# A change to a kernel

A Trainium2 kernel in Tile. Each change is traced through the code before it is run; then its result is given, and at the end why.

## The inputs

From the reference program:

~~~python
D_MODEL = 1024
BATCH = 1
SEQ = 512
DEPTH = 2
BLOCK = 128
RET_HEADS = 4
RET_DIM = 128
SB_HEADS = 8
SB_DIM = 64
DIFF_HEADS = 8
DIFF_DIM = 64
REL_BUCKETS = 32
REL_MAX_DIST = 128
D_FF = 2816
CONV_W = 3
ALPHA = (2 * DEPTH) ** 0.25
BETA = (8 * DEPTH) ** -0.25
LN_EPS = 1e-5
ROPE_BASE = 10000.0
RET_W = RET_HEADS * RET_DIM
SB_W = SB_HEADS * SB_DIM
EVEN_IN = 4 * RET_W + 3 * SB_W
EVEN_SPLITS = [RET_W, 2 * RET_W, 3 * RET_W, 4 * RET_W, 4 * RET_W + SB_W, 4 * RET_W + 2 * SB_W]
DIFF_W = DIFF_HEADS * 2 * DIFF_DIM
ODD_IN = 3 * DIFF_W
N_EVEN = (DEPTH + 1) // 2
N_ODD = DEPTH // 2
DEPTH_2 = 1
MEM_LEN = 256
EPS = 1e-6
SSD_INNER = 2 * D_MODEL
SSD_HEAD_DIM = 64
SSD_HEADS = SSD_INNER // SSD_HEAD_DIM
SSD_GROUPS = 4
SSD_HPG = SSD_HEADS // SSD_GROUPS
SSD_STATE = 128
SSD_CONV = 5
SSD_CHUNK = 128
SSD_XBC = SSD_INNER + 2 * SSD_GROUPS * SSD_STATE
ATTN_HEAD_DIM = 64
ATTN_Q_HEADS = D_MODEL // ATTN_HEAD_DIM
ATTN_KV_HEADS = 4
ATTN_WINDOW = 128
ATTN_BLOCK = 128
def setup_inputs(seed=0):
    out = dict(first_inputs(seed))
    for name, value in second_inputs(seed + 1).items():
        if name != "x":
            out[name + "_2"] = value
    return out
def setup_inputs(seed=0):
    import zlib
    import numpy as np
    out = dict(_drawn_inputs(seed))
    spreads = {}
    factors = {'lam_q1': 8.0,
     'lam_q2': 2.918,
     'lam_k2': 4.496,
     'subln_g': 8.0,
     'conv_b': 4.76,
     'norm_mix_g_2': 3.53,
     'conv_b_2': 3.3,
     'ssd_norm_g_2': 5.574,
     'attn_sink_2': 64.0,
     'norm_xattn_g_2': 8.0,
     'norm_mem_g_2': 8.0,
     'norm_ffn_g_2': 4.266,
     'norm_final_g_2': 8.058,
     'd_skip_2': 8.0}
    for name, (base, spread) in spreads.items():
        noise = np.random.default_rng([zlib.crc32(name.encode()), seed]).standard_normal(out[name].shape)
        drawn = base * np.exp(spread * noise) if base else spread * noise
        out[name] = __import__('jax').numpy.asarray(drawn.astype(out[name].dtype))
    for name, factor in factors.items():
        out[name] = (out[name] * factor).astype(out[name].dtype)
    return out
~~~

## The kernel

This version passes the check below. Parts that the changes do not touch are left out, as marked.

~~~python
import math
from contextlib import ExitStack
import numpy as np
import concourse.bass as bass
import concourse.tile as tile
from concourse import mybir
from concourse._compat import with_exitstack
F32 = mybir.dt.float32
F32R = mybir.dt.float32r
AF = mybir.ActivationFunctionType
ALU = mybir.AluOpType
AX = mybir.AxisListType
PSUM = bass.MemoryType.PSUM
DRAM = bass.MemoryType.DRAM
P = 128
S = 512
NT = 4
D = 1024
DFF = 2816
KF = DFF // P
MEM = 256
NEG = -1.0e30
ALPHA = (2 * 2) ** 0.25
LN_EPS = 1e-5
RMS_EPS = 1e-6
LAM_INIT = 0.8 - 0.6 * math.exp(-0.3 * 1)
EXP_SET = "natural_log_exp_and_others"
Z0, XS0, B0, C0, DT0, Q0, KV0, GS0, GA0 = 0, 2048, 4096, 4608, 5120, 5184, 6208, 6720, 7744
LAT = {"rms": 3.0, "ln": 4.5, "lnrms": 7.5}
PASS = 0.216
def _layout(parts):
    at, out = 0, {}
    for name, n in parts:
        out[name] = (at, n)
        at += n
    return out, at
_CL, _CN = _layout(
    [
        ("ident", P),
        ("le", P),
        ("ge", P),
        ("onehot", 640),
        ("rows", 4),
        ("delta", 16),
        ("rope", NT * 64),
        ("half", 1),
    ]
)
def _t5_bucket(rel):
    n = np.maximum(rel, 0)
    nf = np.maximum(n, 1).astype(np.float32)
    large = 16 + (
        np.log(nf / np.float32(16)) / np.float32(math.log(128 / 16)) * np.float32(16)
    ).astype(np.int32)
    return np.where(n < 16, n, np.minimum(large, 31))
def _constants():
    c = np.zeros((P, _CN), np.float32)
    def put(name, a):
        at, n = _CL[name]
        c[: a.shape[0], at : at + n] = a
    i = np.arange(P)
    put("ident", np.eye(P, dtype=np.float32))
    le = (i[:, None] <= i[None, :]).astype(np.float32)
    put("le", le)
    put("ge", le.T)
    rel = 511 - np.arange(640)
    oh = np.zeros((33, 640), np.float32)
    oh[_t5_bucket(rel), np.arange(640)] = 1.0
    oh[:, rel < 0] = 0.0
    oh[32, rel < 0] = NEG
    put("onehot", oh)
    gi, kind, head = (i // 32) % 2, (i // 8) % 4, i % 8
    rows = np.zeros((P, 4), np.float32)
    for k in range(4):
        rows[:, k] = kind == k
    put("rows", rows)
    put("delta", ((gi * 8 + head)[:, None] == np.arange(16)[None]).astype(np.float32))
    t = np.arange(S, dtype=np.float32)
    inv = (np.float32(10000.0) ** (-np.arange(32, dtype=np.float32) / np.float32(32))).astype(np.float32)
    ang = (t[:, None] * inv[None]).astype(np.float32)
    rope = np.stack([np.cos(ang), np.sin(ang)], 1).astype(np.float32)
    put("rope", rope.reshape(NT, P, 64).transpose(1, 0, 2).reshape(P, NT * 64))
    put("half", np.full((P, 1), -0.5, np.float32))
    inv = (np.float32(10000.0) ** (-np.arange(0, 128, 2, dtype=np.float32) / np.float32(128))).astype(np.float32)
    ang = (t[:, None] * inv[None]).astype(np.float32)
    lg = np.log(1.0 - 2.0 ** (-5.0 - np.arange(4, dtype=np.float64)))
    qd = np.exp(lg[None] * (np.arange(S)[:, None] - 256.0))
    kd = np.exp(lg[None] * (256.0 - np.arange(S)[:, None])) * 128.0**-0.5
    cs = np.stack([np.cos(ang), np.sin(ang)], 1).astype(np.float64)
    ret = np.stack([cs[:, :, None] * qd[:, None, :, None], cs[:, :, None] * kd[:, None, :, None]], 1)
    k = np.arange(64)
    sel = np.zeros((64, 2, P), np.float32)
    for b in range(2):
        src = (i // 64) * 32 + (2 * b + gi) * 8 + head
        sel[:, b] = k[:, None] == src[None]
    return c, ret.astype(np.float32).reshape(S, 2 * 2 * 4 * 64), sel.reshape(64, 2 * P)
class Net:
    def __init__(self, ctx, tc, t):
        self.tc, self.nc, self.t = tc, tc.nc, t
        nc = self.nc
        pool = lambda name, bufs, **k: ctx.enter_context(tc.tile_pool(name=name, bufs=bufs, **k))
        self.cp = pool("cp", 1)
        self.wr = pool("wr", 2)
        self.wp = pool("wp", 4)
        self.t4p = pool("t4p", 4)
        self.sm = pool("sm", 4)
        self.mmp = pool("mmp", 4, space=PSUM)
        self.n = 0
        self.c = self.cp.tile([P, _CN], F32, name="consts")
        nc.scalar.dma_start(self.c[:, :P], t["consts"][:, :P])
        self.ident = self.con("ident")
        self.x = self.cp.tile([P, NT, D], F32, name="x")
        self.xh = self.cp.tile([P, 8, S], F32R, name="xh")
        self.xl = self.cp.tile([P, 8, S], F32R, name="xl")
        names = ("norm_mix_g_2", "norm_xattn_g_2", "norm_mem_g_2", "norm_ffn_g_2")
        self.gains = self.cp.tile([P, 4, 8], F32, name="gains")
        self.gain_of = {n: i for i, n in enumerate(names)}
        self.lanes = []
        self.ready = 0
        self.asked, self.raws, self.split_q, self.taken = [], [], [], 0
        self.loaded = 0
    def start(self):
        nc, t = self.nc, self.t
        for i in range(NT):
            if i == 2:
                self._load()
                self._load()
            nc.sync.dma_start(self.x[:, i], t["x"][0, i * P : (i + 1) * P])
        nc.scalar.dma_start(self.c[:, P:], t["consts"][:, P:])
        rows = self.t4((8, 4, P))
        for n, i in self.gain_of.items():
            nc.scalar.dma_start(rows[:, i], t[n][0].rearrange("(f p) -> f p", p=P))
        for i in range(NT):
            self.to_x(self.x[:, i], i, self.mmt)
            yield 0.9
        ps = self.mmt((P, 4, 8))
        for i in range(4):
            nc.tensor.transpose(ps[:, i], rows[:, i], self.ident[:8, :8])
        nc.vector.tensor_copy(self.gains, ps)
        yield 0.1
    def con(self, name, parts=P):
        at, n = _CL[name]
        return self.c[:parts, at : at + n]
    def nm(self, base):
        self.n += 1
        return f"{base}_{self.n}"
    def mmt(self, shape=(P, S)):
        return self.mmp.tile(list(shape), F32, tag="mm", name=self.nm("mm"))
    def t4(self, shape=(P, D), dt=F32):
        return self.t4p.tile(list(shape), dt, tag="t4", name=self.nm("t4"))
    def small(self, n, parts=P):
        tag, bufs = ("s8", 28) if n <= 8 else ("s24", 6)
        return self.sm.tile([parts, n], F32, tag=tag, bufs=bufs, name=self.nm("sm"))
    def run(self, main):
        now, main_at, cond = 0.0, 0.0, None
        main_live = True
        while True:
            pick = None
            for lane in self.lanes:
                if not lane["q"]:
                    continue
                if lane["cond"] is not None and lane["cond"]():
                    lane["cond"] = None
                if lane["cond"] is None and lane["at"] <= now:
                    pick = lane
                    break
            if pick is None and main_live:
                if cond is not None and cond():
                    cond = None
                if cond is None and main_at <= now:
                    pick = "main"
            if pick is None:
                waits = [l["at"] for l in self.lanes if l["q"] and l["cond"] is None]
                if main_live and cond is None:
                    waits.append(main_at)
                if not waits:
                    assert not main_live and not any(l["q"] for l in self.lanes), "stuck"
                    return
                now = max(now, min(waits))
                continue
            gen = main if pick == "main" else pick["q"][0]
            try:
                v = next(gen)
            except StopIteration:
                if pick == "main":
                    main_live = False
                else:
                    pick["q"].pop(0)
                continue
            if callable(v):
                if pick == "main":
                    cond = v
                else:
                    pick["cond"] = v
            elif v >= 0:
                now += v
            elif pick == "main":
                main_at = now - v
            else:
                pick["at"] = now - v
    def lane(self):
        lane = {"q": [], "at": 0.0, "cond": None}
        self.lanes.append(lane)
        return lane
    def ask_cols(self, w, c0, n=2):
        wide = int(P * n)
        each = min(wide, P)
        src = w[:, c0 : c0 + wide].rearrange("(k p) c -> p k c", p=P)
        cuts = [(slice(None), slice(None), slice(i, i + each)) for i in range(0, wide, each)]
        self.asked.append((src, [P, 8, wide], cuts, (8, each)))
    def ask_rows(self, w, k0, nk, c0):
        src = w[k0 * P : (k0 + nk) * P, c0 : c0 + S].rearrange("(k p) c -> p k c", p=P)
        self.asked.append((src, [P, nk, S], [(slice(None), slice(2 * i, 2 * i + 2)) for i in range(nk // 2)], (2, S)))
    def ask_toks(self, w, c0):
        self.ask_rows(w, 0, 4, c0)
        self.ask_rows(w, 4, 4, c0)
    def _load(self):
        src, shape, cuts, form = self.asked[self.loaded]
        raw = self.wr.tile(shape, F32, tag="wraw", name=self.nm("wraw"))
        self.nc.sync.dma_start(raw, src)
        self.raws.extend((raw[c], form) for c in cuts)
        self.loaded += 1
    def _split(self):
        nc = self.nc
        raw, (a, b) = self.raws.pop(0)
        hi = self.wp.tile([P, a * b], F32R, tag="whi", name=self.nm("whi"))
        lo = self.wp.tile([P, a * b], F32R, tag="wlo", name=self.nm("wlo"))
        v = lambda x: x.rearrange("p (a b) -> p a b", a=a)
        nc.scalar.activation(v(hi), raw, AF.Copy)
        nc.vector.tensor_tensor(v(lo), raw, v(hi.bitcast(F32)), ALU.subtract)
        self.split_q.append((v(hi), v(lo)))
    def take(self, n=1, ahead=2):
        while len(self.split_q) < n + ahead:
            while len(self.raws) < 4 and self.loaded < len(self.asked):
                self._load()
            if not self.raws:
                break
            self._split()
        while len(self.raws) < 3 and self.loaded < len(self.asked):
            self._load()
        out, self.split_q = self.split_q[:n], self.split_q[n:]
        assert len(out) == n
        return out
    def mm3(self, out, ah, al, bh, bl, first, last):
        mm = self.nc.tensor.matmul
        mm(out, al, bh, start=first, stop=False)
        mm(out, ah, bl, start=False, stop=False)
        mm(out, ah, bh, start=False, stop=last)
    def evac2(self, ps, hi, lo):
        self.nc.scalar.activation(hi, ps, AF.Copy)
        self.nc.vector.tensor_tensor(lo, ps, hi.bitcast(F32), ALU.subtract)
    def feat(self, piece, xs=None, cols=slice(0, S), ps=None, n=S):
        hi, lo = piece
        if xs is None:
            xs = [(self.xh[:, k], self.xl[:, k]) for k in range(8)]
        ps = self.mmt((P, n)) if ps is None else ps
        for k, (h, l) in enumerate(xs):
            self.mm3(ps[:, cols], hi[:, k], lo[:, k], h[:, cols], l[:, cols], k == 0, k == 7)
        return ps
    def feats_by_half(self, n):
        pieces = self.take(n)
        out = [self.mmt() for _ in range(n)]
        for h in range(2):
            yield lambda: self.ready >= 2 * h + 2
            for p, ps in zip(pieces, out):
                self.feat(p, cols=slice(256 * h, 256 * h + 256), ps=ps)
                yield 12 * PASS
        return out
    def toks(self, evac, nt=NT, xs=None, wait=False, hold=None):
        xh, xl = (self.xh, self.xl) if xs is None else xs
# ... lines 271 to 283 left out
    def bcast(self, vec):
        g = self.t4()
        self.nc.scalar.dma_start(g, vec.partition_broadcast(P))
        return g
    def rsqrt(self, out, in_, scale, eps):
        nc = self.nc
        n = in_.shape[-1]
        v = self.small(n)
        nc.vector.tensor_scalar(v, in_, scale, eps, ALU.mult, ALU.add)
        nc.gpsimd.tensor_tensor(out, v, self.con("half").to_broadcast([P, n]), ALU.pow)
    def to_feat(self, src, t, xh, xl, ps_tile, gain=None):
        nc = self.nc
        ts = slice(t * P, (t + 1) * P)
        for h in range(2):
            ps = ps_tile((P, 4, P))
            ks = slice(4 * h, 4 * h + 4)
            for k in range(4):
# ... lines 301 to 305 left out
            for k in range(4):
# ... lines 307 to 309 left out
                nc.vector.scalar_tensor_tensor(xl[:, f, ts], ps[:, k], g, xh[:, f, ts].bitcast(F32), ALU.mult, ALU.subtract)
    def to_x(self, src, t, ps_tile, gain=None):
        assert self.ready == t
        self.to_feat(src, t, self.xh, self.xl, ps_tile, gain)
        self.ready = t + 1
    def ask_out(self, w, order):
        groups = [order[i : i + 2] for i in range(0, len(order), 2)]
        for h in range(2):
            for g in groups:
                if len(g) == 2 and g[1] == g[0] + 1:
                    self.ask_rows(w, 2 * g[0], 4, h * S)
                else:
                    for a in g:
                        self.ask_rows(w, 2 * a, 2, h * S)
    def out_proj(self, y, order, scale, norm, tail=2, conds=None):
        nc, tc = self.nc, self.tc
        self.ready = 0
        def mms(acc, t, a, piece):
            hi, lo = piece
            ts = slice(t * P, (t + 1) * P)
            for j in range(2):
                yh, yl = y[2 * a + j]
                self.mm3(
                    acc, yh[:, ts], yl[:, ts], hi[:, j], lo[:, j],
                    a == order[0] and j == 0, a == order[-1] and j == 1,
                )
        def add(acc, t, h):
            xt = self.x[:, t, h * S : (h + 1) * S]
            if scale == 1.0:
                nc.vector.tensor_tensor(xt, acc, xt, ALU.add)
            else:
                nc.vector.scalar_tensor_tensor(xt, xt, scale, acc, ALU.mult, ALU.add)
            norm.half(t, h)
        with tc.tile_pool(name=self.nm("accp"), bufs=4, space=PSUM, reuse_waits="tile") as accp:
            acct = lambda shape=(P, S): accp.tile(list(shape), F32, tag="acc", name=self.nm("acc"))
# ... lines 345 to 371 left out
class LayerNorm:
    def __init__(self, net, g, b, out=None):
        self.net, self.g, self.b, self.out = net, g, b, out
        self.st = {}
        self.done = 0
    def load(self):
        self.gt, self.bt = self.net.bcast(self.g), self.net.bcast(self.b)
    def half(self, t, h):
        net = self.net
        if h == 0:
            self.st[t] = net.small(12)
        net.nc.vector.bn_stats(self.st[t][:, 6 * h : 6 * h + 6], net.x[:, t, h * S : (h + 1) * S])
    def apply(self, t):
        net, nc = self.net, self.net.nc
        xt = net.x[:, t]
        mv = net.small(2)
        nc.vector.bn_aggr(mv, self.st[t])
        r = net.small(1)
        net.rsqrt(r, mv[:, 1:2], 1.0, LN_EPS)
        nc.vector.scalar_tensor_tensor(xt, xt, mv[:, 0:1], self.gt, ALU.subtract, ALU.mult)
        nc.vector.scalar_tensor_tensor(xt, xt, r, self.bt, ALU.mult, ALU.add)
    def finish(self, t, ps_tile):
        net, nc = self.net, self.net.nc
        xt = net.x[:, t]
        self.apply(t)
        if self.out is not None:
            nc.scalar.dma_start(self.out[0, t * P : (t + 1) * P], xt)
        yield -LAT["ln"]
        if self.out is None:
            net.to_x(xt, t, ps_tile)
        self.done += 1
        yield 0.9
class RmsNorm:
    def __init__(self, net, g, out=None, first=None):
        self.net, self.g, self.out, self.first = net, g, out, first
        self.st = {}
        self.done = 0
    def load(self):
        if self.first is not None:
            self.first.load()
        if self.out is not None:
            self.gt = self.net.bcast(self.net.t[self.g])
    def half(self, t, h):
        net = self.net
        if self.first is not None:
            self.first.half(t, h)
            return
        if h == 0:
            self.st[t] = net.small(2)
        junk = net.t4((P, S))
        net.nc.scalar.activation(junk, net.x[:, t, h * S : (h + 1) * S], AF.Square, accum_out=self.st[t][:, h : h + 1])
    def finish(self, t, ps_tile):
        net, nc = self.net, self.net.nc
        xt = net.x[:, t]
        h = net.t4()
        ss = net.small(1)
        if self.first is not None:
            self.first.apply(t)
            nc.scalar.activation(h, xt, AF.Square, accum_out=ss)
        else:
            nc.vector.tensor_tensor(ss, self.st[t][:, 0:1], self.st[t][:, 1:2], ALU.add)
        r2 = net.small(1)
        net.rsqrt(r2, ss, 1.0 / D, RMS_EPS)
        if self.out is not None:
            nc.vector.scalar_tensor_tensor(h, xt, r2, self.gt, ALU.mult, ALU.mult)
            nc.sync.dma_start(self.out[0, t * P : (t + 1) * P], h)
        else:
            nc.vector.tensor_scalar(h, xt, r2, None, ALU.mult)
        yield -LAT["rms"] if self.first is None else -LAT["lnrms"]
        if self.out is None:
            net.to_x(h, t, ps_tile, self.g)
        self.done += 1
        yield 0.9
class Raw:
    def __init__(self, net, out):
        self.net, self.out, self.done = net, out, 0
    def load(self):
        pass
    def half(self, t, h):
        pass
    def finish(self, t, ps_tile):
        self.net.nc.sync.dma_start(self.out[0, t * P : (t + 1) * P], self.net.x[:, t])
        self.done += 1
        yield 0.0
def load_cols(net, pool, name, dram, n, reps):
    nc = net.nc
    out = pool.tile([P, reps, n], F32, name=name)
    rows = net.t4((n, reps, P))
    nc.scalar.dma_start(rows, dram.rearrange("r (f p) -> f r p", p=P))
    ps = net.mmt((P, reps, n))
    for r in range(reps):
        nc.tensor.transpose(ps[:, r], rows[:, r], net.ident[:n, :n])
    nc.vector.tensor_copy(out, ps)
    return out
def ask_even(net):
    w_in, w_out = net.t["w_in_even"][0], net.t["w_out_even"][0]
    net.ask_cols(w_in, 4 * S, 1)
    net.ask_cols(w_in, 4 * S + P, 1)
    net.ask_cols(w_in, 5 * S)
    net.ask_toks(w_in, 3 * S)
    net.ask_toks(w_in, 6 * S)
    net.ask_toks(w_in, 0)
    net.ask_cols(w_in, 4 * S + 256)
    net.ask_cols(w_in, 5 * S + 256)
    net.ask_toks(w_in, S)
    net.ask_toks(w_in, 2 * S)
    net.ask_out(w_out, [2, 3, 0, 1])
def even_mixer(net, norm):
    nc, tc = net.nc, net.tc
    with ExitStack() as es:
        pool = es.enter_context(tc.tile_pool(name="even", bufs=1, reuse_waits="tile"))
        b8 = lambda name, shape, dt=F32: pool.tile(list(shape), dt, tag="b8", bufs=8, name=name)
        q2 = lambda base, dt=F32: pool.tile([P, S], dt, tag="q2", bufs=12, name=net.nm(base))
        lanes = [net.lane(), net.lane()]
        left = {"stick": 16, "ret": 4}
        with tc.tile_pool(name="ebig", bufs=2, space=PSUM, reuse_waits="tile") as bigp:
            def queries_keys(first=None):
                out = []
                for i in range(4):
                    if first is not None:
                        ps = first[i]
                    else:
                        ps = net.feat(net.take()[0])
                        yield 24 * PASS
                    a = q2("sqk")
                    nc.scalar.activation(a, ps, AF.Copy, scale=0.125 if i < 2 else 1.0)
                    out.append(a)
                return out
            def attend(half, qk):
                for j in range(2):
                    for qb in reversed(range(NT)):
                        lanes[j]["q"].append(stick(net, bigp, q2, qk[j], qk[2 + j], sv, 2 * half + j, qb, ysh, ysl, left))
            first = yield from net.feats_by_half(4)
            qk = yield from queries_keys(first)
            rg = b8("rg", (P, NT, S))
            yield from net.toks(lambda i, ps: nc.scalar.activation(rg[:, i], ps, AF.Silu))
            ysh, ysl = b8("ysh", (P, 4, S), F32R), b8("ysl", (P, 4, S), F32R)
            tc.keep_in_program_order(nc.scalar.preload_act_table_set(EXP_SET))
            sv = b8("sv", (P, NT, S))
            yield from net.toks(lambda i, ps: nc.vector.tensor_copy(sv[:, i], ps))
            attend(0, qk)
            ret = Retention(net, b8, q2, rg)
            yield from net.toks(ret.evac_qk(0))
            qk = yield from queries_keys()
            attend(1, qk)
            yield from net.toks(ret.evac_qk(1))
            ret.vt = b8("rv", (P, NT, S))
            yield from net.toks(lambda i, ps: nc.scalar.activation(ret.vt[:, i], ps, AF.Copy))
            ret.yh, ret.yl = b8("yrh", (P, 4, S), F32R), b8("yrl", (P, 4, S), F32R)
            for h in range(4):
                lanes[h % 2]["q"].append(ret.head(h, left))
            yield lambda: left["stick"] == 0
        y = [(ret.yh[:, k], ret.yl[:, k]) for k in range(4)] + [(ysh[:, k], ysl[:, k]) for k in range(4)]
        ok = {2: 4, 3: 4, 0: 2, 1: 0}
        yield from net.out_proj(y, [2, 3, 0, 1], ALPHA, norm, conds=lambda a: lambda: left["ret"] <= ok[a])
        for l in lanes:
            net.lanes.remove(l)
def stick(net, bigp, q2, sq, sk, sv, hp, qb, yh, yl, left):
    nc = net.nc
    n = (qb + 1) * P
    qs = slice(qb * P, n)
    z = bigp.tile([P, 2, S], F32, tag="big", name=net.nm("z"))[:, :, :n]
    for i in range(2):
        r = slice(64 * i, 64 * i + 64)
        nc.tensor.matmul(z[:, i], sq[r, qs], sk[r, :n], start=True, stop=True)
    t1 = net.t4((P, 2, S))[:, :, :n]
    nc.scalar.activation(t1, z, AF.Abs)
    nc.scalar.activation(t1, t1, AF.Exp, scale=-1.0)
    nc.scalar.activation(t1, t1, AF.Ln, bias=1.0)
    nc.vector.scalar_tensor_tensor(t1, z, 0.0, t1, ALU.max, ALU.add)
    sel = dict(pattern=[[0, 2], [-1, P]], compare_op=ALU.is_gt, base=0, channel_multiplier=1)
    nc.gpsimd.affine_select(out=t1[:, :, qs], in_=t1[:, :, qs], fill=0.0, **sel)
    for i in range(2):
        nc.vector.tensor_tensor_scan(t1[:, i, ::-1], t1[:, i, ::-1], t1[:, i, ::-1], 0.0, ALU.add, ALU.bypass)
    nc.vector.tensor_tensor(t1, z, t1, ALU.subtract)
    nc.gpsimd.affine_select(out=t1[:, :, qs], in_=t1[:, :, qs], fill=NEG, **sel)
    yield 2 * n * 0.00167
    yield -(2.0 + n * 0.012)
    nc.scalar.activation(t1, t1, AF.Exp)
    yield -(0.4 + n * 0.0017)
    aT = []
    for i in range(2):
        tp = net.mmt((P, NT, P))
        for b in range(qb + 1):
            nc.tensor.transpose(tp[:, b], t1[:, i, b * P : (b + 1) * P], net.ident)
        a = q2("aT").rearrange("p (b q) -> p b q", b=NT)
        if i == 0:
            nc.vector.tensor_copy(a[:, : qb + 1], tp[:, : qb + 1])
        else:
            nc.scalar.activation(a[:, : qb + 1], tp[:, : qb + 1], AF.Copy)
        aT.append(a)
        yield (qb + 1) * 0.11
    yield -1.5
    ps = net.mmt((P, P))
    for i in range(2):
        h = 2 * hp + i
        for b in range(qb + 1):
            nc.tensor.matmul(ps[64 * i : 64 * i + 64], sv[:, b, 64 * h : 64 * h + 64], aT[i][:, b], start=b == 0, stop=b == qb)
    net.evac2(ps, yh[:, hp, qs], yl[:, hp, qs])
    left["stick"] -= 1
    yield 2 * (qb + 1) * 0.22
class Retention:
    def __init__(self, net, b8, q2, rg):
        self.net, self.b8, self.q2, self.g = net, b8, q2, rg
        self.tab = net.t["ret_tab"].rearrange("(n p) (a b c) -> n p a b c", p=P, a=2, b=2)
        self.qkT = {}
    def evac_qk(self, a):
        net, nc = self.net, self.net.nc
        dst = self.qkT[a] = self.b8(f"r{a}T", (P, 4, S))
        lane = net.lane()
        def evac(i, ps):
            tab = self.q2("rtab").rearrange("p (a b) -> p a b", a=2)
            nc.scalar.dma_start(tab, self.tab[i, :, a])
            pv = ps.rearrange("p (h r d) -> p h r d", h=4, r=2)
            cs = [
                tab[:, j].rearrange("p (h d) -> p h d", h=4).unsqueeze(2).to_broadcast([P, 4, 2, 64])
                for j in range(2)
            ]
            rab = net.t4((P, 2, 4, 2, 64))
            ra, rb = rab[:, 0], rab[:, 1]
            nc.vector.tensor_tensor(ra, pv, cs[0], ALU.mult)
            nc.vector.tensor_tensor(rb, pv[:, :, ::-1], cs[1], ALU.mult)
            nc.gpsimd.tensor_tensor(ra[:, :, 0], ra[:, :, 0], rb[:, :, 0], ALU.subtract)
            nc.gpsimd.tensor_tensor(ra[:, :, 1], ra[:, :, 1], rb[:, :, 1], ALU.add)
            lane["q"].append(flip(i, ra))
        def flip(i, ra):
            yield -8.0
            tp = net.mmt((P, 4, P))
            for h in range(4):
                nc.tensor.transpose(tp[:, h], ra[:, h].rearrange("p r d -> p (r d)"), net.ident)
            nc.scalar.activation(dst[:, :, i * P : (i + 1) * P], tp, AF.Copy)
            yield 0.44
            if i == NT - 1:
                net.lanes.remove(lane)
        return evac
    def head(self, h, left):
        net, nc = self.net, self.net.nc
        qT, kT = self.qkT[0], self.qkT[1]
        sT = []
        for b in range(NT):
            n = S - b * P
            s = self.q2("rsT")
            sT.append(s)
            ps = net.mmt()
            nc.tensor.matmul(ps[:, :n], kT[:, h, b * P : (b + 1) * P], qT[:, h, b * P :], start=True, stop=True)
            nc.vector.tensor_tensor(s[:, :P], ps[:, :P], net.con("le"), ALU.mult)
            if n > P:
                nc.scalar.activation(s[:, P:n], ps[:, P:n], AF.Copy)
# ... lines 620 to 649 left out
def ask_odd(net):
    w_in, w_out = net.t["w_in_odd"][0], net.t["w_out_odd"][0]
    for hp in range(4):
        if hp % 2 == 0:
            net.ask_toks(w_in, 2 * D + hp * 256)
        net.ask_cols(w_in, hp * 256)
        net.ask_cols(w_in, D + hp * 256)
    net.ask_out(w_out, [0, 1, 2, 3])
def odd_mixer(net, norm):
    nc, tc, t = net.nc, net.tc, net.t
    with ExitStack() as es:
        pool = es.enter_context(tc.tile_pool(name="odd", bufs=1, reuse_waits="tile"))
        q2 = lambda base, dt=F32: pool.tile([P, S], dt, tag="q2", bufs=18, name=net.nm(base))
        one = lambda name, shape: pool.tile(list(shape), F32, name=name)
        with tc.tile_pool(name="obig", bufs=2, space=PSUM, reuse_waits="tile") as bigp:
            bias = rel_table(net, es, pool, bigp)
            neglam, gain = lam_and_gain(net, one)
            yh = pool.tile([P, 8, S], F32R, name="oyh")
            yl = pool.tile([P, 8, S], F32R, name="oyl")
            lanes = [net.lane(), net.lane()]
            done = set()
            for hp in range(4):
# ... lines 672 to 685 left out
                for j in range(2):
                    h = 2 * hp + j
                    lanes[j]["q"].append(diff_head(net, bigp, q2, h, qk[j], qk[2 + j], v, bias, neglam, gain, yh, yl, done))
            y = [(yh[:, k], yl[:, k]) for k in range(8)]
            yield lambda: len(done) == 8
# ... lines 691 to 695 left out
def rel_table(net, es, pool, bigp):
    nc, tc = net.nc, net.tc
    dp = es.enter_context(tc.tile_pool(name="odram", bufs=1, space=DRAM))
    aug = pool.tile([33, 8], F32, name="rel_aug")
    nc.vector.memset(aug, 1.0)
    nc.scalar.dma_start(aug[:32], net.t["rel_bias"])
    ps = bigp.tile([P, 2, S], F32, tag="big", name="rel_ps")
# ... lines 703 to 708 left out
    scratch = dp.tile([8, P, 641], F32, name="rel_rows")
    nc.scalar.dma_start(scratch[:, :, :640], row.unsqueeze(1).to_broadcast([8, P, 640]))
    out = pool.tile([P, 8, S], F32, name="rel_tab")
    src = scratch[:, :, :]
    src = bass.AP(tensor=src.tensor, offset=src.offset + 127, ap=[[640, P], [P * 641, 8], [1, S]])
    nc.scalar.dma_start(out, src)
    return out
def lam_and_gain(net, one):
    nc, t = net.nc, net.t
# ... lines 718 to 730 left out
    nc.vector.tensor_scalar(gain, gain, 1.0 - LAM_INIT, None, ALU.mult)
    return lam, gain
def diff_head(net, bigp, q2, h, sq, sk, v, bias, neglam, gain, yh, yl, done):
    nc = net.nc
# ... lines 735 to 737 left out
    for qb in range(NT):
        n = (qb + 1) * P
        qs = slice(qb * P, n)
        z = bigp.tile([P, 2, S], F32, tag="big", name=net.nm("z"))[:, :, :n]
# ... lines 742 to 751 left out
        nm = net.small(2)
# ... lines 753 to 814 left out
def ask_branch(net, br, g):
    for c in range(2):
        net.ask_rows(br, 4 * g, 4, c * S)
def hybrid_mixer(net):
    nc, tc = net.nc, net.tc
    with ExitStack() as es:
        dp = es.enter_context(tc.tile_pool(name="hdram", bufs=1, space=DRAM))
        spill = dp.tile([S, D], F32, name="x_spill")
        bigp = es.enter_context(tc.tile_pool(name="hbig", bufs=2, space=PSUM, reuse_waits="tile"))
        acc = net.x.rearrange("p a (b c) -> p (a b) c", c=S)
        kv = {}
        with tc.tile_pool(name="ssd", bufs=1, reuse_waits="tile") as pool:
            yield from Ssd(net, pool, bigp, acc, spill).main()
        with tc.tile_pool(name="swa", bufs=1, reuse_waits="tile") as pool:
            yield from window_attention(net, pool, bigp, acc)
        for i in range(NT):
            nc.scalar.dma_start(net.x[:, i], spill[i * P : (i + 1) * P])
class Ssd:
    def __init__(self, net, pool, bigp, acc, spill):
        self.net, self.pool, self.bigp, self.acc, self.spill = net, pool, bigp, acc, spill
        self.xt, self.B, self.C, self.y, self.done, self.pairs = {}, {}, {}, {}, set(), {}
    def q2(self, base, dt=F32):
        return self.pool.tile([P, S], dt, tag="q2", bufs=28, name=self.net.nm(base))
    def main(self):
        net, nc, pool, t = self.net, self.net.nc, self.pool, self.net.t
        self.lanes = [net.lane(), net.lane(), net.lane()]
        self.zs = pool.tile([P, NT, S], F32, tag="z", bufs=1, name="z0")
        self.setup()
        yield from net.toks(self.evac_z, wait=True)
        for i in range(NT):
            nc.scalar.dma_start(self.spill[i * P : (i + 1) * P], net.x[:, i])
        (p,) = net.take()
        ps = net.mmt()
        hi, lo = p
        for k in range(8):
            net.mm3(ps[:64], hi[:, k], lo[:, k], net.xh[:, k], net.xl[:, k], k == 0, k == 7)
        yield 24 * PASS
        self.lanes[2]["q"].append(self.decays(ps))
        for g in range(4):
            yield from self.xbc(g)
            self.spawn(g)
            if g:
                yield lambda: g - 1 in self.done
                yield from self.branch(g - 1)
                self.zs = pool.tile([P, NT, S], F32, tag="z", bufs=1, name=f"z{g}")
                self.zready = -1
                yield from net.toks(self.evac_z)
            self.zready = g
        yield lambda: 3 in self.done
        yield from self.branch(3)
        for l in self.lanes:
            net.lanes.remove(l)
    def setup(self):
        net, nc, pool, t = self.net, self.net.nc, self.pool, self.net.t
        one = lambda name, shape, dt=F32: pool.tile(list(shape), dt, name=name)
# ... lines 870 to 891 left out
    def evac_z(self, i, ps):
        net, nc = self.net, self.net.nc
        z = self.zs[:, i]
        nc.scalar.activation(z, ps, AF.Tanh, scale=0.5)
        nc.vector.scalar_tensor_tensor(z, z, 1.0, ps, ALU.add, ALU.mult)
    def decays(self, ps):
        net, nc = self.net, self.net.nc
# ... lines 899 to 945 left out
        self.base, self.stat = [], []
        k = net.con("rows")
        for b in range(2):
            for src, sides in ((cum, "mv"), (sv, "st")):
# ... lines 950 to 968 left out
        ps = net.mmt((P, NT, 64))
# ... lines 970 to 976 left out
    def conv(self, ps, f):
        nc = self.net.nc
        a = self.q2("xc")
        nc.scalar.activation(a, ps, AF.Identity, bias=self.cb[:, 0, f : f + 1], scale=self.cw[:, 2, f : f + 1])
        for tap in (0, 1, 3, 4):
            o = tap - 2
            dst, src = (slice(-o, S), slice(0, S + o)) if o < 0 else (slice(0, S - o), slice(o, S))
            nc.vector.scalar_tensor_tensor(a[:, dst], ps[:, src], self.cw[:, tap, f : f + 1], a[:, dst], ALU.mult, ALU.add)
        th = self.q2("xth")
        nc.scalar.activation(th, a, AF.Tanh)
        nc.vector.scalar_tensor_tensor(a, th, 1.0, a, ALU.add, ALU.mult)
        return a
    def xbc(self, g):
        net, nc = self.net, self.net.nc
        lane = self.lanes[2]
# ... lines 992 to 1003 left out
    def flip(self, g, xs):
        net, nc = self.net, self.net.nc
        yield -5.0
        xt = self.q2("xt").rearrange("p (c f) -> p c f", c=NT)
        tp = net.mmt((P, NT, P))
        for c in range(NT):
            nc.tensor.transpose(tp[:, c], xs[:, c * P : (c + 1) * P], net.ident)
        nc.scalar.activation(xt, tp, AF.Copy)
        self.xt[g].append(xt)
        yield 0.44
    def keys(self, g):
        net, nc = self.net, self.net.nc
        yield -5.0
        B, C = self.B[g], self.C[g]
# ... lines 1018 to 1022 left out
        ps = net.mmt((P, NT, P))
# ... lines 1024 to 1029 left out
    def spawn(self, g):
        left = {"n": 4}
        for j in range(4):
            self.lanes[j % 2]["q"].append(self.pair(g, j, left))
        self.lanes[1]["q"].append(self.finish(g, left))
    def pair(self, g, j, left):
        net, nc, bigp = self.net, self.net.nc, self.bigp
        b, gi = divmod(g, 2)
        bt, cb = self.pairs[g]
        C, xt = self.C[g], self.xt[g][j]
        x4 = xt.rearrange("p c (h d) -> p c h d", h=2)
        big = lambda n: bigp.tile([P, 2, S], F32, tag="big", name=net.nm(n))
        at = lambda d: 32 * d + 8 * g + 2 * j
# ... lines 1043 to 1056 left out
        E = []
        for d in range(2):
            f = big("seg")
            fv = f.rearrange("p a (c h l) -> p (a c) h l", c=2, h=2)
            r = slice(64 * d, 64 * d + 64)
# ... lines 1062 to 1075 left out
        yield -1.0
        st = big("st").rearrange("p a (c f) -> p a c f", c=4)
        for d in range(2):
            for c in range(3):
# ... lines 1080 to 1100 left out
        yield 1.8
        yo = big("yo").rearrange("p a (c f) -> p a c f", c=4)
        for d in range(2):
            for c in range(3):
# ... lines 1105 to 1118 left out
    def finish(self, g, left):
        net, nc = self.net, self.net.nc
# ... lines 1121 to 1132 left out
        for k in range(4):
# ... lines 1134 to 1136 left out
            yh, yl = (self.pool.tile([P, S], F32R, tag="yT", bufs=8, name=net.nm("yT")) for _ in range(2))
# ... lines 1138 to 1145 left out
        net, nc = self.net, self.net.nc
# ... lines 1147 to 1160 left out
def window_attention(net, pool, bigp, acc):
    nc, tc, t = net.nc, net.tc, net.t
    b8 = lambda name, shape, dt=F32: pool.tile(list(shape), dt, tag="b8", bufs=7, name=name)
    one = lambda name, shape: pool.tile(list(shape), F32, name=name)
    lanes = [net.lane(), net.lane()]
# ... lines 1166 to 1177 left out
    def turn(src, n, i, dst):
        pv = src.rearrange("p (h r d) -> p h r d", h=n, r=2)
        cs = [rope[:, i, a].unsqueeze(1).unsqueeze(1).to_broadcast([P, n, 2, 32]) for a in range(2)]
        rab = pool.tile([P, 2, n, 2, 32], F32, tag="rt", bufs=3, name=net.nm("rt"))
        ra, rb = rab[:, 0], rab[:, 1]
        nc.vector.tensor_tensor(ra, pv, cs[0], ALU.mult)
        nc.vector.tensor_tensor(rb, pv[:, :, ::-1], cs[1], ALU.mult)
        for o in dst(ra):
            nc.gpsimd.tensor_tensor(o[:, :, 0], ra[:, :, 0], rb[:, :, 0], ALU.subtract)
            nc.gpsimd.tensor_tensor(o[:, :, 1], ra[:, :, 1], rb[:, :, 1], ALU.add)
        return ra
    def flip(src, i, dst, scale):
        yield -5.0
        tp = net.mmt((P, 4, P))
        for k in range(4):
            nc.tensor.transpose(tp[:, k], src[:, k * P : (k + 1) * P], net.ident)
        nc.scalar.activation(dst[:, :, i * P : (i + 1) * P], tp, AF.Copy, scale=scale)
        count["flip"] += 1
        yield 0.44
    def evac_kv(i, ps):
        nc.scalar.activation(v[:, i], ps[:, 256:], AF.Copy)
        dup = net.t4((P, 4, 2, 2, 32))
        turn(ps[:, :256], 4, i, lambda ra: [dup[:, :, a] for a in range(2)])
        flips["q"].append(flip(dup.rearrange("p h a r d -> p (h a r d)"), i, kT, 1.0))
    def evac_q(qT):
        def evac(i, ps):
            ra = turn(ps, 8, i, lambda ra: [ra])
            flips["q"].append(flip(ra.rearrange("p h r d -> p (h r d)"), i, qT, 0.125))
        return evac
    yield from net.toks(evac_kv, hold=few)
    y = {}
    for half in range(2):
        qT = b8(f"qT{half}", (P, 4, S))
        yield from net.toks(evac_q(qT), hold=few)
        want = 4 * half + 8
        for kv in (2 * half, 2 * half + 1):
            y[kv] = b8(f"wy{kv}", (P, 2, 2, S), F32R)
            for qb in range(NT):
                lanes[qb % 2]["q"].append(
                    window_item(net, pool, bigp, qT[:, 2 * (kv % 2) : 2 * (kv % 2) + 2], kT, v, mask, sink, kv, qb, y[kv], count, want)
                )
    th_a = [None, None]
# ... lines 1220 to 1226 left out
        ps = net.feat(net.take()[0])
# ... lines 1228 to 1236 left out
        ps = net.feat(net.take()[0], xs)
# ... lines 1238 to 1245 left out
def window_item(net, pool, bigp, qT, kT, v, mask, sink, kv, qb, y, count, want):
# ... lines 1247 to 1256 left out
    for a in range(2):
        z = bigp.tile([P, 2, S], F32, tag="big", name=net.nm("z"))[:, :, :n]
# ... lines 1259 to 1268 left out
    nm = net.small(4)
# ... lines 1270 to 1285 left out
    for b in range(nb):
# ... lines 1287 to 1289 left out
        p = pool.tile([P, S], F32, tag="pT", bufs=6, name=net.nm("pT"))
# ... lines 1291 to 1307 left out
def ask_cross(net):
    q = lambda n: net.t[n + "_2"][0]
    net.ask_out(q("w_mix_out"), [0, 1, 2, 3])
    for i in range(4):
        net.ask_cols(q("w_xattn_kv"), i * 256)
    for i in range(4):
        net.ask_cols(q("w_xattn_q"), i * 256)
    for i in range(2):
        net.ask_toks(q("w_xattn_kv"), D + i * S)
    net.ask_out(q("w_xattn_out"), [0, 1, 2, 3])
def cross_attention(net, norm0, norm1):
    nc, tc, t = net.nc, net.tc, net.t
    with tc.tile_pool(name="cross", bufs=1, reuse_waits="tile") as pool:
        one = lambda name, shape, dt=F32: pool.tile(list(shape), dt, name=name)
        mh, ml = one("memh", (P, 8, MEM), F32R), one("meml", (P, 8, MEM), F32R)
        lane = net.lane()
# ... lines 1324 to 1334 left out
        lanes = [net.lane(), net.lane()]
        pT = [one(f"xpT{i}", (P, 4, S)) for i in range(2)]
        count = {"n": 0}
        for hp in range(2):
            qx = [pool.tile([P, S], F32, tag="qx", bufs=8, name=net.nm("qx")) for _ in range(4)]
# ... lines 1340 to 1370 left out
        net.rsqrt(r, ss, 1.0 / D, RMS_EPS)
        nc.vector.scalar_tensor_tensor(h, m, r, g, ALU.mult, ALU.mult)
        yield -8.0
        net.to_feat(h, i, mh, ml, net.mmt)
        yield 0.9
def cross_item(net, pool, hp, qb, qx, kx, pT, count):
    nc = net.nc
    qs = slice(qb * P, (qb + 1) * P)
    z = net.mmt((P, 2, MEM))
    for i in range(2):
        for d in range(2):
            nc.tensor.matmul(z[:, i], qx[2 * i + d][:, qs], kx[:, 4 * hp + 2 * i + d], start=d == 0, stop=d == 1)
    nm = net.small(2)
    nc.vector.tensor_reduce(nm, z, AX.X, ALU.max)
    nc.vector.tensor_scalar(nm, nm, -1.0, None, ALU.mult)
    s = pool.tile([P, 2, MEM], F32, tag="xs", bufs=3, name=net.nm("xs"))
    l = net.small(2)
    yield 1.7
    yield -1.0
    for i in range(2):
        nc.scalar.activation(s[:, i], z[:, i], AF.Exp, bias=nm[:, i : i + 1], accum_out=l[:, i : i + 1])
    rl = net.small(2)
    nc.vector.reciprocal(rl, l)
    for i in range(2):
        nc.vector.tensor_scalar(s[:, i], s[:, i], rl[:, i : i + 1], None, ALU.mult)
    yield -2.5
    tp = net.mmt((P, 4, P))
    for i in range(2):
        for b in range(2):
            nc.tensor.transpose(tp[:, 2 * i + b], s[:, i, b * P : (b + 1) * P], net.ident)
    nc.vector.tensor_copy(pT[:, :, qs], tp)
    count["n"] += 1
    yield 0.44
def ask_ffn(net, w_up, w_down):
    for f0 in range(0, KF, 2):
        net.ask_cols(w_up, f0 * P)
        net.ask_cols(w_up, DFF + f0 * P)
    net.ask_out(w_down, list(range(KF // 2)))
def ffn(net, name, conv, gate_first, norm):
    nc, tc = net.nc, net.tc
    scale = ALPHA if conv is not None else 1.0
    with tc.tile_pool(name=name, bufs=1, reuse_waits="tile") as pool:
        if conv is not None:
            cw = load_cols(net, pool, f"cw{name}", conv[0], 2 * KF, 3)
            cb = load_cols(net, pool, f"cb{name}", conv[1], 2 * KF, 1)
        gh = pool.tile([P, KF, S], F32R, name=f"gh{name}")
        gl = pool.tile([P, KF, S], F32R, name=f"gl{name}")
        first = yield from net.feats_by_half(2)
        for f0 in range(0, KF, 2):
            acc = [net.t4((P, 2, S)) for _ in range(2)]
            for s in range(2):
                gate = (s == 0) == gate_first
                for j in range(2):
                    f = f0 + j
                    if first:
                        ps = first.pop(0)
                    else:
                        ps = net.feat(net.take()[0])
                        yield 24 * PASS
                    a = acc[j][:, s]
                    if conv is not None:
                        col = s * KF + f
                        nc.scalar.activation(a, ps, AF.Identity, bias=cb[:, 0, col : col + 1], scale=cw[:, 2, col : col + 1])
                        for tap in (1, 2):
                            nc.vector.scalar_tensor_tensor(
                                a[:, tap:], ps[:, : S - tap], cw[:, 2 - tap, col : col + 1], a[:, tap:],
                                ALU.mult, ALU.add,
                            )
                        if gate:
                            nc.scalar.activation(a, a, AF.Silu)
                        other = acc[j][:, 0]
                    else:
                        if gate:
                            nc.scalar.activation(a, ps, AF.Silu)
                        other = acc[j][:, 0]
                        if s == 1:
                            nc.vector.tensor_tensor(a, ps, other, ALU.mult)
                    if s == 1:
                        if conv is not None:
                            nc.vector.tensor_tensor(a, a, other, ALU.mult)
                        net.evac2(a, gh[:, f], gl[:, f])
        yield from net.out_proj([(gh[:, k], gl[:, k]) for k in range(KF)], list(range(KF // 2)), scale, norm)
@with_exitstack
def network(ctx: ExitStack, tc: tile.TileContext, t, out, stop=99):
    nc = tc.nc
    net = Net(ctx, tc, t)
    q = lambda n: t[n + "_2"][0]
    def ln(n, layer, last):
        return LayerNorm(net, t[f"ln{n}_g"][layer], t[f"ln{n}_b"][layer], out if last else None)
    conv = lambda l: (t["conv_w"][l], t["conv_b"][l : l + 1])
    phases = [
        (lambda: ask_even(net), lambda: even_mixer(net, ln(1, 0, stop == 1))),
        (lambda: ask_ffn(net, t["w_up"][0], t["w_down"][0]), lambda: ffn(net, "f0", conv(0), False, ln(2, 0, stop == 2))),
    ]
    phases += [
        (lambda: ask_odd(net), lambda: odd_mixer(net, ln(1, 1, stop == 3))),
        (lambda: ask_ffn(net, t["w_up"][1], t["w_down"][1]), lambda: ffn(net, "f1", conv(1), False, ln(2, 1, stop == 4))),
    ]
    rms = lambda n, last, first=None: RmsNorm(net, n + "_2", out if last else None, first)
    if stop > 4:
        phases[3] = (phases[3][0], lambda: ffn(net, "f1", conv(1), False, rms("norm_mix_g", False, ln(2, 1, False))))
    phases += [
        (lambda: ask_hybrid(net), lambda: hybrid_mixer(net)),
        (
            lambda: ask_cross(net),
            lambda: cross_attention(net, rms("norm_xattn_g", False), Raw(net, out) if stop == 6 else rms("norm_ffn_g", False)),
        ),
        (
            lambda: ask_ffn(net, q("w_ffn_in"), q("w_ffn_out")),
            lambda: ffn(net, "f2", None, True, Raw(net, out) if stop == 7 else RmsNorm(net, "norm_final_g_2", out)),
        ),
    ]
    phases = phases[: stop]
    for ask, _ in phases:
        ask()
    def main():
        lane = net.lane()
        lane["q"].append(net.start())
        for _, phase in phases:
            yield from phase()
    net.run(main())
_INS = [
    "x", "w_in_even", "w_out_even", "w_in_odd", "w_out_odd", "lam_q1", "lam_k1", "lam_q2", "lam_k2", "subln_g",
    "rel_bias", "w_up", "conv_w", "conv_b", "w_down", "ln1_g", "ln1_b", "ln2_g", "ln2_b", "mem_2", "norm_mix_g_2",
    "w_in_2", "conv_w_2", "conv_b_2", "dt_bias_fwd_2", "dt_bias_bwd_2", "a_log_fwd_2", "a_log_bwd_2",
    "d_skip_2", "ssd_norm_g_2", "attn_sink_2", "w_branch_ssd_2", "w_branch_attn_2", "w_mix_out_2",
    "norm_xattn_g_2", "norm_mem_g_2", "w_xattn_q_2", "w_xattn_kv_2", "w_xattn_out_2", "norm_ffn_g_2",
    "w_ffn_in_2", "w_ffn_out_2", "norm_final_g_2",
]
def build(inputs, **kw):
    import concourse.bacc as _bacc
    nc = _bacc.Bacc("TRN2", target_bir_lowering=False, num_devices=1)
    arrays = {f"in_{n}_dram": np.ascontiguousarray(inputs[n]) for n in _INS}
    arrays["in_consts_dram"], arrays["in_ret_tab_dram"], arrays["in_sel_dram"] = _constants()
    t = {
        n[3:-5]: nc.dram_tensor(n, a.shape, mybir.dt.from_np(a.dtype), kind="ExternalInput").ap()
        for n, a in arrays.items()
    }
    out = nc.dram_tensor("out_0_dram", (1, S, D), F32, kind="ExternalOutput").ap()
    with tile.TileContext(nc) as tc:
        network(tc, t, out, **kw)
    return nc, arrays
def kernel(**inputs):
    from concourse.bass_utils import run_bass_kernel_spmd as _run
    nc, arrays = build(inputs)
    r = _run(nc, [arrays], core_ids=[0])
    return r.results[0]["out_0_dram"]
~~~

## The check

Each version is built for the chip and then run in the instruction-level simulator with its race detector on. The run must end, and the outputs must be finite and agree with the reference within bounds. A version can fail by a data race, a semaphore race, a deadlock, NaN or inf, wrong values, a read of memory that it has not written, or a refusal by the build. The simulator fills memory that was never written with NaN and refuses most reads of bytes that still belong to an earlier tile. Tile gives a tile its slot at its first write; tiles of one tag take their slots in the order in which the code first writes them, while other ready work may be reordered; a deadlock over slots is found when the kernel is built. The race detector takes semaphore waits and drains, with what follows from them, as order. Queue order serves between TensorE's matmuls and transposes, except in the row-tile case below; on another engine it does not order a compute instruction's write after an earlier compute instruction's read, whatever the distance. It also counts as data races, when nothing orders them, two engines on one PSUM bank and 32-partition quadrant, reads included; two matmuls from different row tiles of one tiling mode into one bank and quadrant; and two Pool instructions in which different Q7 cores both read or both write the same 16 partitions, the cores being counted from each operand's start partition. A wait on an engine's compute instruction covers its earlier compute instructions. Most reads of SBUF or PSUM bytes last written under another tensor's name are refused, padding included.

## Change 1, to the kernel above

~~~diff
--- before.py
+++ after.py
@@ -130,10 +130,15 @@
         rows = self.t4((8, 4, P))
         for n, i in self.gain_of.items():
             nc.scalar.dma_start(rows[:, i], t[n][0].rearrange("(f p) -> f p", p=P))
+        self.rows0 = rows
+    def begin_x(self, ps_tile):
+        nc, rows = self.nc, self.rows0
         for i in range(NT):
-            self.to_x(self.x[:, i], i, self.mmt)
+            self.to_x(self.x[:, i], i, ps_tile)
             yield 0.9
-        ps = self.mmt((P, 4, 8))
+            if i:
+                yield -4.0
+        ps = ps_tile((P, 4, 8))
         for i in range(4):
             nc.tensor.transpose(ps[:, i], rows[:, i], self.ident[:8, :8])
         nc.vector.tensor_copy(self.gains, ps)
@@ -501,6 +506,7 @@
                 for j in range(2):
                     for qb in reversed(range(NT)):
                         lanes[j]["q"].append(stick(net, bigp, q2, qk[j], qk[2 + j], sv, 2 * half + j, qb, ysh, ysl, left))
+            lanes[0]["q"].append(net.begin_x(lambda shape: bigp.tile([P, 2, S], F32, tag="big", name=net.nm("t0"))[:, 0, : shape[1] * shape[2]].rearrange("p (a b) -> p a b", a=shape[1])))
             first = yield from net.feats_by_half(4)
             qk = yield from queries_keys(first)
             rg = b8("rg", (P, NT, S))
@@ -1483,9 +1489,8 @@
     phases = phases[: stop]
     for ask, _ in phases:
         ask()
+    net.start()
     def main():
-        lane = net.lane()
-        lane["q"].append(net.start())
         for _, phase in phases:
             yield from phase()
     net.run(main())
~~~

### Trace

1. The hunks in order.
 - Hunk 1 ends `start` after the gain-row DMAs with `self.rows0 = rows`. The rest moves into a new generator `begin_x(ps_tile)`, which touches `x`, `xh`, `xl`, `gains` and the t4 tile `rows`. It adds `if i: yield -4.0` and takes PSUM from `ps_tile` in place of `mmt`.
 - Hunk 2 appends `net.begin_x(...)` to `lanes[0]` of `even_mixer`. Its PSUM tiles carry tag "big" of pool ebig (2 slots of [128, 2, 512] fp32).
 - Hunk 3 calls `net.start()` directly before `main` is defined and drops the separate start lane.

2. Is `net.start()` really executed, or does it only make a generator? After hunk 1 all three `yield` statements belong to `begin_x`. The body of `start` keeps the x loop, the constants DMA, the t4 call and the gain DMAs, with no `yield`. It is a plain function, so the call runs it and every DMA is traced.

3. Does `start` find something for `_load` to load? `_load` reads `self.asked[self.loaded]`. The loop `for ask, _ in phases: ask()` runs before `net.start()`, so `asked[0]` and `asked[1]` are the two one-piece column groups of `ask_even`. `loaded` becomes 2 and `raws` holds 2 pieces, in the same order as `asked`.

4. The first trip of `run` is as follows. `lanes` is empty, so main is picked. `even_mixer` creates two lanes, appends `begin_x` to `lanes[0]`, then enters `feats_by_half(4)` with `take(4)`.
 - `take` wants 4 + 2 = 6 splits. With 2 raws it loads group 2 (two pieces), giving 4, then splits one, leaving 3, loads group 3, and so on.
 - The piece order is by `raws.pop(0)`, so pieces 0 to 3 are still the columns for `first[0..3]`.

5. Can raw or split slots deadlock with the new order? Tag wraw has 2 slots, so group 2's DMA needs group 0's split read. That split needs only DMA 0 and a whi/wlo slot. Splits 5 and 6 need whi/wlo slots of pieces 0 and 1 (4 slots), which are freed by matmuls that need `xh`, and therefore the x DMAs. The x DMAs now precede all of `take`'s DMAs in code on `nc.sync`, and the two loads between them use the two free slots. The x DMAs hence depend on no slot. The evacuations of `to_x` are traced after the 6 splits as before, and they share no tag with whi/wlo, so a split waiting for a slot does not hold them back as ready work. No cycle appears.

6. Lane times come next. `feats_by_half` yields the condition `self.ready >= 2`.
 - now = 0: `lanes[0]` runs `to_x` 0 (the assertion `self.ready == t` holds, 0 == 0), giving ready 1, then yields 0.9.
 - i = 1: `to_x` gives ready 2 and yields 0.9, so now = 1.8. Then `yield -4.0` sets at = 5.8.
 - Main runs `feat` for pieces 0 and 1 on columns 0:256, each 12 * 0.216 = 2.592, so now = 6.98. The lane is picked and `to_x` 2 gives ready 3. The next `at` is about 11.9.
 - Main runs pieces 2 and 3, reaching about 13.1. `to_x` 3 gives ready 4, and the next `at` is about 18.
 - Main runs h = 1 (ready >= 4) on columns 256:512 for four pieces, about 10.4 in all. In the middle of this the lane reaches the gain transposes.

 Does a matmul read `xh` columns before they are written? Columns 0:256 are t = 0 and 1, written at ready 2. Columns 256:512 are t = 2 and 3, written at ready 4. The conditions close this.

7. Are accumulation groups harmed? Each `ps` of `feats_by_half` is one 2 KiB bank. The group on columns 0:256 ends (k == 7, stop) before the group on columns 256:512 starts with `start=True` in that bank. The Trainium skill's PSUM page says such a start clears bits and not data, so the finished half stays. Transposes placed between the halves go to other banks (step 8) and clear bits only there.

8. Could the interleaving starve PSUM? The four mm slots are all held by `out` from the h = 0 matmuls until the `queries_keys` evacuations. Transposes 2 and 3 and the gain transposes now fall between those points. If they asked for tag "mm", the h = 1 matmuls would wait on `xh`, which would wait on a slot held by them. The lambda takes `bigp.tile([P, 2, S], ..., tag="big")` instead, and so does the gain tile, since `ps = ps_tile((P, 4, 8))`. Banks are 4 for mm and 2 * 2 for big, 8 in all, unchanged. Each big tile is freed by its own evacuations, so 4 * 2 + 1 = 9 tiles pass through 2 slots.

9. Shapes: `ps_tile((P, 4, P))` gives `[:, 0, :512]` rearranged with a = 4 to [128, 4, 128], one bank. `ps_tile((P, 4, 8))` gives `[:, 0, :32]` rearranged to [128, 4, 8], equal to `gains`. Each transpose takes `rows[:, i]` [8, 128] with an 8x8 identity and writes [128, 8]. The copy reads 32 columns, all written. The unused second bank is never read. The body of `to_feat` is partly left out; its shown call `ps_tile((P, 4, P))` and reads `ps[:, k]` suit the view.

10. PSUM conflicts: the four gain transposes use the same row tile. The next user of a big slot is a `stick` z, whose row tiles at 0 and 64 write `z[:, 0]` and `z[:, 1]`, two separate banks. Tile orders that reuse after the reads of the former tile. The z reads cover `:n`, which matmuls with `start=True` write.

11. Does `rows`, one of 4 t4 slots, live too long? Its last read is traced at about time 18. The first other t4 users are `stick` and `Retention.evac`, traced after `feats_by_half` returns (about 23.5 or later). No fifth t4 tile is traced before the read of `rows`, so that wait cannot close a cycle. `gains` is read only in later phases, long after its copy.

12. Pool life and lane removal: `begin_x` is first in `lanes[0]["q"]`, ahead of every stick. The pool ebig closes only after `left["stick"] == 0`, which needs the sticks of `lanes[0]`, so `begin_x` has ended by then. The old start lane was never removed by name, so no `remove` loses its object. The lane's `at` of about 18 is past when `attend(0, qk)` fills it, so later relative timing is unchanged apart from a common shift.

13. Constants: the identity is column block `:P`, written by the DMA in `Net.__init__`, before the transposes. The other constants are still loaded in `start`, earlier in code than any user.

14. Weighing: no suspicion survives. The riskiest new access is the transposes traced while four mm banks are half-filled; `tag="big"` in the appended lambda closes it, with `self.ready >= 2 * h + 2` guarding the reads of `xh`. A small doubt remains over the left-out lines of `to_feat`. The forecast is that the version passes.

Verdict before the run: it passes the check (chance of passing: 92 in 100).

### Result

The version passed the check.

## Why change 1 passed

A near version deadlocked:

~~~text
DeadlockException: Deadlock detected!
Tile whi_19_149 (needed by I-151, InstActivation from kernel.py::234) is waiting for a slot of tag 'whi' of pool 'wp' (bufs=4); all of that tag's slots are held by whi_12_135, whi_14_139, whi_17_145, whi_9_129.
Tile wraw_21_153 (needed by I-154, InstDMACopy from kernel.py::225) is waiting for a slot of tag 'wraw' of pool 'wr' (bufs=2); all of that tag's slots are held by wraw_11_133, wraw_16_143.
Tile mm_30_273 (needed by I-274, InstMatmult from kernel.py::307) is waiting for a slot of tag 'mm' of pool 'mmp' (bufs=4); all of that tag's slots are held by mm_24_159, mm_25_160, mm_26_161, mm_27_162.
[cut]
~~~

From that version to this one:

~~~diff
--- before.py
+++ after.py
@@ -131,13 +131,13 @@
         for n, i in self.gain_of.items():
             nc.scalar.dma_start(rows[:, i], t[n][0].rearrange("(f p) -> f p", p=P))
-        return self._start(rows)
-    def _start(self, rows):
-        nc = self.nc
+        self.rows0 = rows
+    def begin_x(self, ps_tile):
+        nc, rows = self.nc, self.rows0
         for i in range(NT):
-            self.to_x(self.x[:, i], i, self.mmt)
+            self.to_x(self.x[:, i], i, ps_tile)
             yield 0.9
             if i:
                 yield -4.0
-        ps = self.mmt((P, 4, 8))
+        ps = ps_tile((P, 4, 8))
         for i in range(4):
             nc.tensor.transpose(ps[:, i], rows[:, i], self.ident[:8, :8])
@@ -507,4 +507,5 @@
                     for qb in reversed(range(NT)):
                         lanes[j]["q"].append(stick(net, bigp, q2, qk[j], qk[2 + j], sv, 2 * half + j, qb, ysh, ysl, left))
+            lanes[0]["q"].append(net.begin_x(lambda shape: bigp.tile([P, 2, S], F32, tag="big", name=net.nm("t0"))[:, 0, : shape[1] * shape[2]].rearrange("p (a b) -> p a b", a=shape[1])))
             first = yield from net.feats_by_half(4)
             qk = yield from queries_keys(first)
@@ -1489,6 +1490,5 @@
     for ask, _ in phases:
         ask()
-    lane = net.lane()
-    lane["q"].append(net.start())
+    net.start()
     def main():
         for _, phase in phases:
~~~

The risky place is the wait before the second half. `feats_by_half` takes four `mmt` tiles, writes columns 0:256 of each, then waits on `self.ready >= 2 * h + 2`, that is for `to_x` 3. Tag "mm" has 4 slots, and the four tiles free theirs only after the second half.

The added `yield -4.0` places `to_x` 2 and 3 among those matmuls. In the near version they called `self.mmt`. `to_x` 2 still fitted, since only mm_24 and mm_25 had been written. After mm_26 and mm_27 all four slots were held, and the message shows mm_30 waiting on exactly mm_24 to mm_27. By a count of the `nm` calls, mm_30 is the first tile of `to_x` 3. Its transposes feed the `xh` and `xl` columns that the second half needs, so the cycle closes. The waits of whi_19 and wraw_21 are likely consequences, because the pieces stay in use until the second half.

The passing version draws these tiles from ebig through `tag="big"` in the appended lambda. Each is released by its own evacuation, and no `stick` tile comes before them. The deciding rule, that a tile gets its slot at its first write, comes from the stated check; the holders come from the message. The build gave no program for the near version.

On a chip. No chip run of this version is shown, and a pass in the simulator leaves that open.

The trace in hindsight. The forecast was right. Step 8 decided it and named the cycle that the near version hit. Its "all held by `out` from the h = 0 matmuls", applied to transposes 2 as well, is false: two slots were held at `to_x` 2 and four only from `to_x` 3. Step 11: "Its last read is traced at about time 18" should be about 19.15, since 13.97 + 2 * 2.592 passes before the lane is picked; its conclusion stands. The pass settles the doubt over the left-out lines of `to_feat` for this build, and the slot question of step 5.

To carry over. When delayed work is interleaved with matmul groups that hold every slot of a PSUM tag across a wait, check that the work which ends the wait takes its tiles from another tag, counting slots from first writes rather than from `tile` calls.
